# A change to a kernel

A Trainium2 kernel in raw Bass. Each change is traced through the code before it is run; then its result is given, and at the end why.

## The inputs

From the reference program:

~~~python
D_MODEL = 1024
BATCH = 1
SEQ = 512
DEPTH = 1
CHUNK = 64
N_META = 16
META_PAD = (CHUNK - N_META % CHUNK) % CHUNK
RMS_EPS = 1e-6
GLA_HEADS = 4
GLA_DK = D_MODEL // 8
GLA_DV = D_MODEL // 4
GLA_GATE_RANK = 16
GLA_GATE_NORM = 16.0
GLA_QK = GLA_HEADS * GLA_DK
GLA_VW = GLA_HEADS * GLA_DV
SSD_D_INNER = 2 * D_MODEL
SSD_HEADDIM = 64
SSD_HEADS = SSD_D_INNER // SSD_HEADDIM
SSD_GROUPS = 4
SSD_HPG = SSD_HEADS // SSD_GROUPS
SSD_STATE = 128
SSD_CONV = 4
SSD_BC = SSD_GROUPS * SSD_STATE
SSD_XBC = SSD_D_INNER + 2 * SSD_BC
PEER_HEADS = 8
PEER_N_KEYS = 128
PEER_N_EXPERTS = PEER_N_KEYS * PEER_N_KEYS
PEER_KEY_DIM = 256
PEER_HALF = PEER_KEY_DIM // 2
PEER_TOPK = 16
PEER_BLOCK = 256
IN_SPLITS = (GLA_QK, GLA_QK, GLA_VW, GLA_VW, GLA_GATE_RANK, SSD_D_INNER, SSD_XBC, SSD_HEADS, D_MODEL, D_MODEL)
IN_WIDTH = GLA_QK * 2 + GLA_VW * 2 + GLA_GATE_RANK + SSD_D_INNER + SSD_XBC + SSD_HEADS + 2 * D_MODEL
MIX_W = D_MODEL
HEAD_DIM = 64
ATTN_W = MIX_W // 2
def setup_inputs(seed=0):
    out = dict(first_inputs(seed))
    for name, value in second_inputs(seed + 1).items():
        if name != "x":
            out[name + "_2"] = value
    return out
def setup_inputs(seed=0):
    import zlib
    import numpy as np
    out = dict(_drawn_inputs(seed))
    spreads = {}
    factors = {'attn_sinks_2': 5.375,
     'mix_post_norm_2': 3.501,
     'ffn_pre_norm_2': 3.547,
     'conv_b_2': 6.953,
     'ffn_post_norm_2': 4.627}
    for name, (base, spread) in spreads.items():
        noise = np.random.default_rng([zlib.crc32(name.encode()), seed]).standard_normal(out[name].shape)
        drawn = base * np.exp(spread * noise) if base else spread * noise
        out[name] = __import__('jax').numpy.asarray(drawn.astype(out[name].dtype))
    for name, factor in factors.items():
        out[name] = (out[name] * factor).astype(out[name].dtype)
    return out
~~~

## The kernel

This version passes the check below. Parts that the changes do not touch are left out, as marked.

~~~python
from contextlib import ExitStack
import numpy as np
import concourse.bass as bass
from concourse import mybir
F32 = mybir.dt.float32
F32R = mybir.dt.float32r
U32 = mybir.dt.uint32
ALU = mybir.AluOpType
ACT = mybir.ActivationFunctionType
AX = mybir.AxisListType.X
P = 128
D = 1024
KD = D // P
SEQ = 512
META = 16
L = META + SEQ
NB = SEQ // P
CH = 64
EPS = 1e-6
RING = 4
GLA_HEADS, GLA_DK, GLA_DV, GATE_RANK = 4, 128, 256, 16
SSD_GROUPS, SSD_HPG, SSD_HD = 4, 8, 64
SSD_HEADS = SSD_GROUPS * SSD_HPG
PEER_HEADS, KEYS, TOPK = 8, 128, 16
# ... lines 25 to 32 left out
def places(widths):
    at, out = 0, {}
# ... lines 35 to 74 left out
class Core:
# ... lines 76 to 81 left out
    def sems(self, phase, names):
        self.in_use += [self.nc.alloc_semaphore(name=f"{phase}_{n}") for n in names.split()]
        return self.in_use[-len(names.split()):]
# ... lines 85 to 99 left out
def load_phase(k, name, pairs):
    (loaded,) = k.sems(name, "loaded")
# ... lines 102 to 107 left out
def store_phase(k, name, to, source):
    (stored,) = k.sems(name, "stored")
# ... lines 110 to 114 left out
def norm_phase(k, name, src, dst, weight, groups, tiles, n, add=None):
# ... lines 116 to 118 left out
    squared, square_used, summed, root, recip, scaled = k.sems(name, "squared square_used summed root recip scaled")
    with ExitStack() as ctx:
# ... lines 121 to 126 left out
        with nc.Block() as block:
# ... lines 128 to 156 left out
            def _(dve):
                nc.vector.memset(eps[:], EPS).then_inc(scaled, 1)
                done = 1
                for g in range(groups):
# ... lines 161 to 165 left out
                    for t in range(tiles):
                        m = g * tiles + t
                        if weight is None:
                            nc.vector.tensor_tensor(dst[:, m, :], src[:, m, :], rstd[:, g % 2, :],
                                                    ALU.mult).then_inc(scaled, 1)
                        else:
                            nc.vector.scalar_tensor_tensor(dst[:, m, :], src[:, m, :], weight[:, m:m + 1],
                                                           rstd[:, g % 2, :], ALU.mult, ALU.mult).then_inc(scaled, 1)
# ... lines 174 to 182 left out
def split_phase(k, name, src, pair, tiles):
    nc = k.nc
    high_done, low_done = k.sems(name, "high_done low_done")
    high, low = pair
    with nc.Block() as block:
# ... lines 188 to 192 left out
        def _(dve):
            for t in range(tiles):
                dve.wait_ge(high_done, t + 1)
                nc.vector.tensor_tensor(low[:, t, :], src[:, t, :], high[:, t, :].bitcast(F32), ALU.subtract).then_inc(low_done, 1)
def product_phase(k, name, w_dram, x, kt, mt, n, finish, dst=None, other=None, at=0, source=None, silu_from=None):
# ... lines 198 to 204 left out
    product, psum_read, gate_out, written, high_done, low_done = k.sems(
        name, "product psum_read gate_out written high_done low_done")
    x_high, x_low, x_low_pool = k.sems(name, "x_high x_low x_low_pool") if source is not None else (None,) * 3
    w_in = k.sems(name, " ".join(f"w_in{r}" for r in range(raws)))
    gated = finish in ("times_silu", "times_gate", "gate_add")
    func = {"silu": ACT.Silu, "times_silu": ACT.Silu, "times_gate": ACT.Sigmoid, "gate_add": ACT.Sigmoid}.get(finish, ACT.Copy)
    with ExitStack() as ctx:
        def sb(nm, shape, dt=F32):
            return ctx.enter_context(nc.sbuf_tensor(f"{name}_{nm}", shape, dt))
# ... lines 214 to 223 left out
        def split_source(engine, op, tiles, done):
            if source is not None:
                for t in tiles:
                    engine.wait_ge(x_high, t + 1)
                    op(x[1][:, t, :], source[:, t, :], x[0][:, t, :].bitcast(F32), ALU.subtract).then_inc(done, 1)
        with nc.Block() as block:
# ... lines 230 to 241 left out
            def _(pe):
# ... lines 243 to 246 left out
                with pe.Fori(0, mt // U) as g:
                    for r in range(U):
                        pe.wait_ge(low_done, g * U + (r + 1 + raws))
                        pe.wait_ge(psum_read, g * U + (r + 1))
                        for c in range(kt):
                            cols = slice(c * P, (c + 1) * P)
# ... lines 253 to 263 left out
            def finish_tile(dve, g, r):
# ... lines 265 to 268 left out
                elif gated:
                    dve.wait_ge(psum_read, m + (1 + per))
                    if finish == "gate_add":
                        nc.vector.tensor_tensor(temp2[:], temp[:, r % 2, :], flat(other, m), ALU.mult).then_inc(gate_out, 1)
# ... lines 273 to 275 left out
                    else:
                        nc.vector.tensor_tensor(flat(dst, m), flat(dst, m), temp[:, r % 2, :], ALU.mult).then_inc(gate_out, 1)
# ... lines 278 to 322 left out
def small_products_phase(k, name, hn, w_low, low, w_dt, dt_raw):
    nc = k.nc
    done, evicted = k.sems(name, "done evicted")
# ... lines 326 to 352 left out
def gla_phase(k, name, hn, low, gate_w, wq, wk, wv, o):
    nc = k.nc
    SC = GLA_DK ** -0.5
    (q_in, k_in, v_in, q_done, k_done, v_done, gate_done, gate_abs, gate_exp, gate_ln, lg_done, g_done, g_last, e_done, to_last,
     prod, kdt_done, att_done, kdt_ready, v_ready, kv_done, state, att_copy, att_ready, o_done, o_out, head_gate, cleared,
     high_done, low_done) = k.sems(
        name, "q_in k_in v_in q_done k_done v_done gate_done gate_abs gate_exp gate_ln lg_done g_done g_last e_done to_last prod "
              "kdt_done att_done kdt_ready v_ready kv_done state att_copy att_ready o_done o_out head_gate cleared high_done low_done")
    with ExitStack() as ctx:
        def sb(n, shape):
            return ctx.enter_context(nc.sbuf_tensor(f"{name}_{n}", shape, F32))
# ... lines 364 to 374 left out
        B = k.banks
# ... lines 376 to 379 left out
        def state_bank(c):
            if c == 0:
                return B[:, 1, 0:256]
            bank, at = 4 + 2 * ((c - 1) % 2) + (c - 1) // 4, ((c - 1) // 2 % 2) * 256
            return B[:, bank, at:at + 256]
        with nc.Block() as block:
# ... lines 386 to 398 left out
            def _(pe):
                pe.sem_inc(v_done, 1)
                pe.sem_inc(gate_done, 1)
                with pe.Fori(0, GLA_HEADS) as h:
# ... lines 403 to 408 left out
                    for i, sem in enumerate((q_done, k_done)):
# ... lines 410 to 422 left out
                    for b in range(NB + 1):
                        cols = block_cols(b) if b < NB else slice(0, P)
# ... lines 425 to 436 left out
                    for c in range(1, 9):
                        b, half = (c - 1) // 2, (c - 1) % 2
# ... lines 439 to 446 left out
                    for c in range(8):
                        b, half = (c - 1) // 2, (c - 1) % 2
                        rows = slice(0, META) if c == 0 else slice(half * CH, half * CH + CH)
# ... lines 450 to 500 left out
            def _(dve):
                nc.vector.memset(att[:], 0.0).then_inc(cleared, 1)
                dve.wait_ge(cleared, 1)
                with dve.Fori(0, GLA_HEADS) as h:
# ... lines 505 to 512 left out
                    nc.vector.scalar_tensor_tensor(lg[:], B[:, 6, :], 0.0, ab[:], ALU.min, ALU.subtract).then_inc(lg_done, 1)
# ... lines 514 to 521 left out
                    for to, bank, sc, e in ((qe, 0, SC, e_pos), (qn, 0, SC, e_neg), (kn, 2, 1.0, e_neg), (ke, 2, 1.0, e_pos),
# ... lines 523 to 525 left out
                        nc.vector.scalar_tensor_tensor(to[:].rearrange(two, h=2), B[:, bank:bank + 2, 0:264], sc,
                                                       e[:].rearrange(two, h=2), ALU.mult, ALU.mult).then_inc(prod, 1)
# ... lines 528 to 538 left out
                    for c in range(1, 8):
                        dve.wait_ge(state, h * 8 + c)
                        kv = state_bank(c)
                        nc.vector.scalar_tensor_tensor(S[:, c, :], S[:, c - 1, :], e_pos[:, META + c * CH - 1:META + c * CH],
                                                       kv, ALU.mult, ALU.add).then_inc(state, 1)
def ssd_prep_phase(k, name, dt, bias, a_log, acum, e_acum, to_end, e_total, e_total_m):
    nc = k.nc
    B = k.banks
    (biased, abs_done, u_done, v, neg, sums, diff, e_diff, exps) = k.sems(
# ... lines 548 to 550 left out
    with ExitStack() as ctx:
        def sb(nm):
            return ctx.enter_context(nc.sbuf_tensor(f"{name}_{nm}", [P, n], F32))
# ... lines 554 to 557 left out
        with nc.Block() as block:
            @block.vector
            def _(dve):
                done = [0]
                def step(ins):
                    ins.then_inc(v, 1)
                    done[0] += 1
                    dve.wait_ge(v, done[0])
# ... lines 566 to 579 left out
                nc.vector.scalar_tensor_tensor(a[:].rearrange("p (b n) -> p b n", n=SSD_HEADS), dt[:], -1.0,
                                               ea[:, 0:SSD_HEADS].unsqueeze(1).to_broadcast([P, NB + 1, SSD_HEADS]),
                                               ALU.mult, ALU.mult).then_inc(neg, 1)
# ... lines 583 to 587 left out
                nc.vector.tensor_tensor(to_end_f[:, 0:nx], B[:, 1, 0:nx], acum_f[:, 0:nx], ALU.subtract).then_inc(diff, 1)
                nc.vector.tensor_tensor(to_end_f[0:META, nx:n], B[0:META, 1, nx:n], acum_f[0:META, nx:n],
                                        ALU.subtract).then_inc(diff, 1)
# ... lines 591 to 593 left out
            def _(act):
# ... lines 595 to 602 left out
                for half in range(2):
                    nc.scalar.activation(e_total[:, half].rearrange(flat), B[:, 2 + half, 0:nx], ACT.Exp).then_inc(exps, 1)
# ... lines 605 to 617 left out
def ssd_phase(k, name, hn, w_xbc, conv, skip, dt, acum, e_acum, to_end, e_total, e_total_m, y, spare):
    nc = k.nc
    B = k.banks
    T, H, HD = 6, SSD_HPG, SSD_HD
    SIDE = {0: (0, 1), 1: (2, 3), 2: (4,)}
    LOW_AFTER = {1: (2,), 3: (3,), 4: (4, 5)}
    w_in = k.sems(name, "w_in0 w_in1 w_in2")
    (high_done, low_done, params, product, raw_out, tap, act_done, skipped, x_turned, x_used, b_turned, b_out, cb_done, diag, row_done,
     diff, absd, seg, m_ready, kv_done, decayed, state, inter_scaled, y_done, y_tok, y_turned, y_out, passed, passed_pool) = k.sems(
        name, "high_done low_done params product raw_out tap act_done skipped x_turned x_used b_turned b_out cb_done diag row_done "
              "diff absd seg m_ready kv_done decayed state inter_scaled y_done y_tok y_turned y_out passed passed_pool")
    with ExitStack() as ctx:
        def sb(n, shape):
            return ctx.enter_context(nc.sbuf_tensor(f"{name}_{n}", shape, F32))
# ... lines 632 to 649 left out
        with nc.Block() as block:
# ... lines 651 to 661 left out
            def _(pool):
# ... lines 663 to 669 left out
                with pool.Fori(0, SSD_GROUPS) as g:
# ... lines 671 to 684 left out
                    for j in range(4):
                        pool.wait_ge(act_done, g * T + j + 3)
                        pool.sem_inc(passed_pool, 1)
                        nc.gpsimd.tensor_scalar(xd[:, j, :], xc[:, 2 + j, :], dg[:, j:j + 1], None, ALU.mult).then_inc(skipped, 1)
# ... lines 689 to 691 left out
            def _(pe):
                pe.sem_inc(product, 2)
                pe.sem_inc(row_done, 2)
                with pe.Fori(0, SSD_GROUPS) as g:
                    def row_part(b):
# ... lines 697 to 701 left out
                        nc.tensor.matmul(B[r, 6 + b % 2, 0:H * n], k.const("same")[r, r] if b < NB else k.const("ones")[r, r],
                                         X[r, b % 2, 0:H * n], start=True, stop=True).then_inc(row_done, 1)
# ... lines 704 to 722 left out
                    for c in range(1, 9):
                        b, half = (c - 1) // 2, (c - 1) % 2
                        nc.tensor.matmul(B[half * CH:half * CH + CH, 3, b * CH:b * CH + CH], xc[:, 0, chunk_cols(c)],
# ... lines 726 to 738 left out
                    def state_part(c):
                        b, half = (c - 1) // 2, (c - 1) % 2
                        rr = meta if c == 0 else slice(half * CH, half * CH + CH)
# ... lines 742 to 760 left out
                    for b in range(NB + 1):
# ... lines 762 to 765 left out
                        for h in range(H):
# ... lines 767 to 785 left out
            def _(act):
                with act.Fori(0, SSD_GROUPS) as g:
# ... lines 788 to 790 left out
                    def decays(b):
                        r, n = (full, HD) if b < NB else (meta, META)
                        act.wait_ge(diff, g * 5 + b + 1)
                        nc.scalar.activation(M[r, b, 0:H * n], M[r, b, 0:H * n], ACT.Abs).then_inc(absd, 1)
                        act.wait_ge(absd, g * 5 + b + 1)
                        nc.scalar.activation(M[r, b, 0:H * n], M[r, b, 0:H * n], ACT.Exp, scale=-1.0).then_inc(seg, 1)
# ... lines 797 to 815 left out
            def _(dve):
# ... lines 817 to 824 left out
                with dve.Fori(0, SSD_GROUPS) as g:
                    def convolve(j):
# ... lines 827 to 830 left out
                        nc.vector.tensor_scalar(to, x, cw[:, j, 3:4], cw[:, j, 4:5], ALU.mult, ALU.add).then_inc(tap, 1)
                        for s in (1, 2, 3):
                            dve.wait_ge(tap, g * 24 + 4 * j + s + 1)
                            nc.vector.scalar_tensor_tensor(to[:, s:L], x[:, 0:L - s], cw[:, j, 3 - s:4 - s], to[:, s:L],
                                                           ALU.mult, ALU.add).then_inc(tap, 1)
                    def difference(b):
                        r, n = (full, HD) if b < NB else (meta, META)
                        dve.wait_ge(row_done, g * 5 + b + 3)
                        nc.vector.tensor_tensor(heads(M[r, b, 0:H * n], n), heads(B[r, 6 + b % 2, 0:H * n], n),
                                                of(acum, r, b, g, n), ALU.subtract).then_inc(diff, 1)
# ... lines 841 to 847 left out
                    for b in range(NB + 1):
# ... lines 849 to 853 left out
                        nc.vector.tensor_tensor(heads(M[r, b, 0:H * n], n), heads(M[r, b, 0:H * n], n),
                                                cb.unsqueeze(1).to_broadcast([r.stop, H, n]), ALU.mult).then_inc(m_ready, 1)
                    for b in range(NB + 1):
                        r = full if b < NB else meta
                        dve.wait_ge(x_turned, g * 5 + b + 1)
                        for to, by in ((xdt, dt), (xend, to_end)):
                            nc.vector.tensor_tensor(heads(to[r, b, :]), heads(B[r, 6 + b % 2, :]), of(by, r, b, g), ALU.mult
                                                    ).then_inc(x_used, 1)
                    def new_state(c):
                        b, half = (c - 1) // 2, (c - 1) % 2
# ... lines 864 to 868 left out
                        by = e_total[:, half, b, bass.ds(g * H, H)].unsqueeze(2).to_broadcast([P, H, HD])
                        nc.vector.tensor_tensor(heads(decay[:]), heads(S[:, (c - 1) % 4, :]), by, ALU.mult).then_inc(decayed, 1)
# ... lines 871 to 874 left out
                    def add_skip(b):
                        cols, n = (block_cols(b), P) if b < NB else (meta, META)
                        dve.wait_ge(skipped, g * 4 + 4)
                        dve.wait_ge(y_turned, g * 5 + b + 1)
                        nc.vector.tensor_tensor(y[:, bass.ds(g * 4, 4), cols], xd[:, :, cols],
                                                B[:, 4 + b % 2, 0:4 * n].rearrange("p (j n) -> p j n", j=4), ALU.add
                                                ).then_inc(y_out, 1)
                    for b in range(NB + 1):
# ... lines 883 to 887 left out
                        if b < NB:
                            nc.vector.tensor_tensor(heads(yt[r, b % 2, :]), heads(B[r, before, :]), of(e_acum, r, b, g), ALU.mult
# ... lines 890 to 895 left out
                            new_state(3 + 2 * b)
                        if b > 0:
                            add_skip(b - 1)
                        if b in (NB - 2, NB - 1):
                            split(g + 1, b - NB + 2)
                    add_skip(NB)
# ... lines 902 to 913 stand in the diff
    H, SIDES = PEER_HEADS, 2 * PEER_HEADS
    LOW = -3.0e38
    TILES = KEYS
    HALVES = 2 * NB
    GROUPS = HALF // PER
    STORES = 8
    KEYS_PART = KEYS // STORES
    (scored, scores_out, steps, passed, exp_need, exp_done, turned, chosen_out, hot_done, spread_done, copied,
     u_high, u_low, u_done, gelu, v_high, v_low, v_done, a_full, a_high, a_low, added) = k.sems(
        name, "scored scores_out steps passed exp_need exp_done turned chosen_out hot_done spread_done copied "
# ... lines 924 to 941 stand in the diff
        ah, al = sb("ah", [P, 2, SEQ], F32R), sb("al", [P, 2, SEQ], F32R)
        weights = picked[:, 2, :].rearrange("p (h n) -> p h n", h=H)
        iota, iota16 = k.const("iota"), k.const("iota16")
        def block_of(b):
            return slice(b * P, (b + 1) * P)
        with nc.Block() as program:
            @program.sync
            def _(sp):
                def store_part(half, part):
                    if part == 0:
                        sp.wait_ge(copied, (half + 1) * GROUPS)
                    r = slice(part * KEYS_PART, (part + 1) * KEYS_PART)
                    sp.dma_start(w_dram[r, :, half * HALF:(half + 1) * HALF].rearrange("i j n -> j i n"), out[:, r, :]
                                 ).then_inc(w_stored, 16)
                for t in range(TILES):
                    if t >= RING:
# ... lines 958 to 964 stand in the diff
                def others(g, r, base):
                    sp.dma_start(ws[:, r, :], w_dram[bass.ds(g * RING + r, 1)].rearrange("a p n -> (a p) n")).then_inc(ws_in[r], 16)
                    sp.dma_start(es[:, r, :], early[bass.ds(g * RING + r, 1)].rearrange("a p n -> (a p) n")).then_inc(es_in[r], 16)
                sp.wait_ge(chosen_out, NB)
                sp.wait_ge(w_stored, 16 * STORES * HALVES)
# ... lines 970 to 983 left out
            def _(pe):
                def score(b):
                    if b:
                        pe.wait_ge(scores_out, b)
                    for r in range(SIDES):
                        last = nc.tensor.matmul(B[:, 4 + r // 4, (r % 4) * KEYS:(r % 4 + 1) * KEYS], q[:, r, block_of(b)],
                                                keys[:, r, :], start=True, stop=True)
                    last.then_inc(scored, 1)
                def spread(n):
                    pe.wait_ge(hot_done, n + 1)
# ... lines 994 to 1001 stand in the diff
                    if b == 0:
                        pe.wait_ge(scores_out, NB)
                    else:
                        pe.wait_ge(chosen_out, b)
                    for j in range(3):
# ... lines 1007 to 1009 left out
                for t in range(TILES):
                    groups = spread_groups(t)
                    if groups and groups[0] % (2 * GROUPS) == 0:
                        turn(groups[0] // (2 * GROUPS))
                    pe.wait_ge(u_low, t + 1)
                    if t >= 2:
                        pe.wait_ge(gelu, t - 1)
                    for c in range(KD):
                        last = product3(nc, B[:, t % 2, :], [a[:, t % 2, c * P:(c + 1) * P] for a in (high, low)],
# ... lines 1019 to 1026 stand in the diff
                    order = range(2, KD + 2) if first else range(KD)
                    for c in order:
                        if first and c >= KD:
                            pe.wait_ge(gelu, TILES - 1 + c - KD)
                        m = c % KD
                        last = product3(nc, B[:, m, :], [a[:, t % 2, m * P:(m + 1) * P] for a in (high, low)],
                                        [a[:, t % 2, :] for a in (ah, al)], first, end)
                    last.then_inc(v_done, 1)
                pe.wait_ge(copied, HALVES * GROUPS)
# ... lines 1036 to 1049 left out
            def _(act):
                def scores_copy(b):
                    act.wait_ge(scored, b + 1)
                    nc.scalar.activation(q[:, :, block_of(b)], B[:, 4:8, :].rearrange("p a (r n) -> p (a r) n", n=KEYS), ACT.Copy
# ... lines 1054 to 1059 left out
                def copy_out(n):
                    act.wait_ge(spread_done, n + 1)
                    half = n // GROUPS
                    if n % GROUPS == 0 and half:
                        act.wait_ge(w_stored, 16 * STORES * half)
                    i = (n % GROUPS) * PER
                    nc.scalar.activation(out[:, :, i:i + PER], B[:, 2 + n % 2, :].rearrange("p (t n) -> p n t", t=PER), ACT.Copy
# ... lines 1067 to 1070 left out
                def choose(b):
                    act.wait_ge(turned, b + 1)
                    nc.scalar.activation(chosen[:, :, block_of(b)], B[:, 4, 0:3 * P].rearrange("p (a n) -> p a n", a=3), ACT.Copy
# ... lines 1074 to 1078 left out
                    nc.scalar.activation(A[:, t % 2, :], B[:, t % 2, :], ACT.Gelu_apprx_tanh).then_inc(gelu, 1)
                    act.wait_ge(gelu, t + 1)
                    act.dma_start(early[t], A[:, t % 2, :]).then_inc(a_stored[t % 2], 16)
                high_part(0)
                scores_copy(0)
                high_part(1)
# ... lines 1085 to 1093 stand in the diff
                    if t + 2 < TILES:
                        high_part(t + 2)
                    for n in groups[-1:]:
                        copy_out(n)
                    finish(t)
                    if 1 <= t + 1 < NB:
# ... lines 1100 to 1115 left out
            def _(pool):
                for t in range(TILES):
# ... lines 1118 to 1120 left out
                    nc.gpsimd.tensor_tensor(low[:, t % 2, :], raw[:, t % RING, :], high[:, t % 2, :].bitcast(F32), ALU.subtract
                                            ).then_inc(u_low, 1)
            @program.vector
            def _(dve):
                done = [0]
                def step(ins):
                    ins.then_inc(steps, 1)
                    done[0] += 1
# ... lines 1129 to 1164 stand in the diff
                                            ).then_inc(exp_need, 1)
                    pos_f = pos[:].rearrange("p h n -> p (h n)")
                    step(nc.vector.tensor_scalar(parts[:, 0, :], pos_f, 4, None, ALU.logical_shift_right))
                    step(nc.vector.tensor_scalar(parts[:, 1, :], pos_f, 15, None, ALU.bitwise_and))
                    settle()
                    step(nc.vector.tensor_copy(partsf[:], parts[:]))
                    settle()
                    for side in range(2):
                        step(nc.vector.tensor_tensor(hot, partsf[:, side, :].unsqueeze(2).to_broadcast([P, P, TOPK]),
                                                     iota16.unsqueeze(1).to_broadcast([P, P, TOPK]), ALU.is_equal))
                        settle()
                        h4 = hot.rearrange("p (h n) a -> p h n a", h=H)
                        step(nc.vector.tensor_tensor(h4, h4, idxf[:, side::2, :].unsqueeze(2).to_broadcast(square), ALU.mult))
                        settle()
                        step(nc.vector.tensor_reduce(picked[:, side, :], hot, AX, ALU.add))
                        settle()
                    dve.wait_ge(exp_done, b + 1)
                    step(nc.vector.tensor_reduce(total[:], weights, AX, ALU.add))
                    settle()
                    step(nc.vector.reciprocal(total[:], total[:]))
                    settle()
                    step(nc.vector.tensor_tensor(weights, weights, total[:].unsqueeze(2).to_broadcast([P, H, TOPK]), ALU.mult))
                    assert done[0] == SCORE_STEPS * (b + 1), done
                def one_hots(n):
                    if n >= 2:
                        dve.wait_ge(spread_done, n - 1)
                    four = slice(n * PER, (n + 1) * PER)
                    nc.vector.tensor_tensor(cols[:, n % 2], iota.unsqueeze(1).to_broadcast([P, PER, P]),
# ... lines 1193 to 1204 stand in the diff
                    dve.wait_ge(ws_in[r], g * 16 + 16)
                    dve.wait_ge(es_in[r], g * 16 + 16)
                    if first and r < 2:
                        dve.wait_ge(a_stored[r], 16 * TILES // 2)
                    else:
                        dve.wait_ge(a_low, g * RING + (r - 1))
                        dve.wait_ge(a_high, g * RING + (r - 1))
                    nc.vector.tensor_tensor(A[:, r % 2, :], es[:, r, :], ws[:, r, :], ALU.mult).then_inc(a_full, 1)
                    dve.wait_ge(v_high, g * RING + (r + 1))
                    nc.vector.tensor_tensor(low[:, r % 2, :], raw[:, r, :], high[:, r % 2, :].bitcast(F32), ALU.subtract
                                            ).then_inc(v_low, 1)
                    dve.wait_ge(a_high, g * RING + (r + 1))
                    nc.vector.tensor_tensor(al[:, r % 2, :], A[:, r % 2, :], ah[:, r % 2, :].bitcast(F32), ALU.subtract
# ... lines 1218 to 1226 left out
def keys_values_phase(k, name, x, w_dram, key, value):
    nc = k.nc
    B = k.banks
    done, out, high_done, low_done = k.sems(name, "done out high_done low_done")
    w_in = k.sems(name, "w_in0 w_in1")
    W = 2 * P
    PARTS = w_dram.shape[2] // W
    with ExitStack() as ctx:
        raw = ctx.enter_context(nc.sbuf_tensor(f"{name}_raw", [P, 2, KD, W], F32))
        w = [ctx.enter_context(nc.sbuf_tensor(f"{name}_{n}", [P, 2, KD, W], F32R)) for n in ("high", "low")]
        with nc.Block() as block:
# ... lines 1238 to 1244 left out
            def _(dve):
                for j in range(PARTS):
# ... lines 1247 to 1251 left out
                    nc.vector.tensor_tensor(w[1][:, j % 2], raw[:, j % 2], w[0][:, j % 2].bitcast(F32), ALU.subtract
# ... lines 1253 to 1269 left out
            def _(act):
                act.wait_ge(done, 1)
                nc.scalar.activation(key[:], B[:, 0, :], ACT.Copy).then_inc(out, 1)
                for j in range(PARTS):
                    act.wait_ge(done, j + 2)
                    n, at = (P, 0) if j == 0 else (W, P + (j - 1) * W)
                    for half in range(2):
                        nc.scalar.activation(value[:, 2 * half:2 * half + 2, at:at + n],
                                             B[:, 1 + 2 * j + half, 0:2 * n].rearrange("p (b n) -> p b n", b=2), ACT.Copy
                                             ).then_inc(out, 1)
def token_mixers_phase(k, name, q, key, value, sinks, out, rq, rkey, gate, rout):
    nc = k.nc
    B = k.banks
    SC, R_SC = A_HD ** -0.5, P ** -0.5
    (q_tile, scored, masked, max_done, exp_done, inv, normed, turned, turned_out, o_done, o_out, sunk) = k.sems(
        name, "q_tile scored masked max_done exp_done inv normed turned turned_out o_done o_out sunk")
    (rotated, cosd, sind, pair, outer, inner_done, att_ready, kz_turned, kz_copied, kv_done, state, v_head, ro_done, ro_out,
     mean_done, centred, squared, var_done, root, r_inv, r_normed, final) = k.sems(
# ... lines 1288 to 1292 left out
    with ExitStack() as ctx:
        def sb(n, shape):
            return ctx.enter_context(nc.sbuf_tensor(f"{name}_{n}", shape, F32))
# ... lines 1296 to 1315 left out
        with nc.Block() as program:
# ... lines 1317 to 1400 left out
            def _(dve):
                dve.sem_inc(masked, 2)
                nc.vector.memset(eps[:], EPS).then_inc(final, 1)
                with dve.Fori(0, R_HEADS) as t:
                    def scale(u):
# ... lines 1406 to 1409 left out
                        nc.vector.tensor_scalar(pr[:, u % 2, 0:n], pr[:, u % 2, 0:n], rinv[:, u:u + 1], None, ALU.mult
                                                ).then_inc(normed, 1)
                    def ret_rotate():
                        for i, (x, s) in enumerate(((rq, 1.0), (rkey, R_SC))):
                            nc.vector.scalar_tensor_tensor(tc[:, i, :], head(x, t), s, cos, ALU.mult, ALU.mult).then_inc(cosd, 1)
                        dve.wait_ge(rotated, t + 1)
                        for i, s in enumerate((1.0, R_SC)):
                            nc.vector.scalar_tensor_tensor(ts[:, i, :], B[:, 5 + i, :], s, sin, ALU.mult, ALU.mult).then_inc(sind, 1)
# ... lines 1418 to 1425 left out
                    def ret_inner():
                        dve.wait_ge(inner_done, t + 1)
                        nc.vector.tensor_tensor(att[:].rearrange(blocks, b=NB), B[:, 7, :].rearrange(blocks, b=NB),
                                                table("dintra", t), ALU.mult).then_inc(att_ready, 1)
                    def ret_states():
                        dve.wait_ge(kv_done, t + 1)
                        nc.vector.tensor_copy(S[:, 1, :], B[:, 6, 0:P]).then_inc(state, 1)
                        for b in (2, 3):
                            dve.wait_ge(state, t * 3 + b - 1)
                            decay = k.consts2[:, bass.ds(t + CONST2_AT["decay"][0], 1)]
                            nc.vector.scalar_tensor_tensor(S[:, b, :], S[:, b - 1, :], decay, B[:, 6, block(b - 1)],
                                                           ALU.mult, ALU.add).then_inc(state, 1)
                    def ret_centre():
                        dve.wait_ge(mean_done, t + 1)
                        nc.vector.scalar_tensor_tensor(cent[:], B[:, 5, :], -1.0 / P, o[:], ALU.mult, ALU.add).then_inc(centred, 1)
                    def ret_finish():
# ... lines 1442 to 1444 left out
                        nc.vector.tensor_tensor(cent[:], cent[:], std[:], ALU.mult).then_inc(r_normed, 1)
                        dve.wait_ge(r_normed, t + 1)
                        nc.vector.tensor_tensor(head(rout, t), cent[:], head(gate, t), ALU.mult).then_inc(final, 1)
                    after = {0: ret_rotate, 2: ret_inner, 4: ret_states, 6: ret_centre}
                    for u, (kv, b) in enumerate(UNITS):
# ... lines 1450 to 1454 left out
                        nc.vector.scalar_tensor_tensor(sc[:, u % 2, 1:1 + n], B[:, u % 2, 0:n], SC, band[:, 2 * P - n:2 * P],
                                                       ALU.mult, ALU.add).then_inc(masked, 1)
# ... lines 1457 to 1502 left out
def gated_conv_phase(k, name, x, source, w_dram, taps, y):
    nc = k.nc
    B = k.banks
    product, tap, gelu, y_full, y_high, y_done, high_done, low_done, x_high, x_low = k.sems(
        name, "product tap gelu y_full y_high y_done high_done low_done x_high x_low")
    w_in = k.sems(name, "w_in0 w_in1 w_in2 w_in3")
    with ExitStack() as ctx:
        def sb(n, shape, dt=F32):
            return ctx.enter_context(nc.sbuf_tensor(f"{name}_{n}", shape, dt))
# ... lines 1512 to 1514 left out
        with nc.Block() as block:
# ... lines 1516 to 1534 left out
            def _(dve):
# ... lines 1536 to 1541 left out
                with dve.Fori(0, 2 * FT // RING) as g:
                    for r in range(RING):
# ... lines 1544 to 1548 left out
                        nc.vector.tensor_scalar(to, a, weight(2), weight(3), ALU.mult, ALU.add).then_inc(tap, 1)
                        for s in (1, 2):
                            dve.wait_ge(tap, g * 3 * RING + (3 * r + s + 3 * RING))
                            nc.vector.scalar_tensor_tensor(to[:, s:SEQ], a[:, 0:SEQ - s], weight(2 - s), to[:, s:SEQ],
                                                           ALU.mult, ALU.add).then_inc(tap, 1)
                        if r % 2 == 1:
                            dve.wait_ge(gelu, g * 2 + (r // 2 + 1))
                            dve.wait_ge(tap, g * 3 * RING + (3 * r + 3 + 3 * RING))
                            nc.vector.tensor_tensor(conv[:, r, :], ge[:, r // 2, :], conv[:, r, :], ALU.mult).then_inc(y_full, 1)
                            dve.wait_ge(y_high, g * 2 + (r // 2 + 1))
                            high, low = (a[:, bass.ds(g * 2 + r // 2, 1), :].rearrange("p a n -> p (a n)") for a in y)
                            nc.vector.tensor_tensor(low, conv[:, r, :], high.bitcast(F32), ALU.subtract).then_inc(y_done, 1)
# ... lines 1561 to 1569 left out
            def _(act):
# ... lines 1571 to 1584 left out
                def turn(g, first):
                    for r in range(RING):
# ... lines 1587 to 1589 left out
                        part = high_part if r % 2 else gelu_part
# ... lines 1591 to 1599 left out
def rows(w):
# ... lines 1601 to 1648 left out
def pair_of(nc, ctx, name, tiles, n):
    return [ctx.enter_context(nc.sbuf_tensor(f"{name}_{part}", [P, tiles, n], F32R)) for part in ("high", "low")]
def first_mixer(k, d, h):
    nc = k.nc
    with ExitStack() as ctx:
        def sb(n, shape):
            return ctx.enter_context(nc.sbuf_tensor(n, shape, F32))
# ... lines 1656 to 1659 left out
        with ExitStack() as scan:
            def sb2(n, shape):
                return scan.enter_context(nc.sbuf_tensor(n, shape, F32))
# ... lines 1663 to 1667 left out
            with ExitStack() as inner:
                hn_full = inner.enter_context(nc.sbuf_tensor("hn_full", [P, KD, L], F32))
                w_low = inner.enter_context(nc.sbuf_tensor("w_low", [P, KD, GATE_RANK], F32))
# ... lines 1671 to 1686 left out
            for half in range(2):
                product_phase(k, f"ups{half}", d["w_up_ssd"], y_pair, KD, KD, SEQ, "add" if half else "copy", dst=mixed_x,
                              at=half * D, source=y_x[:, half * KD:(half + 1) * KD, :])
# ... lines 1690 to 1700 left out
def first_experts(k, d, hx):
    nc = k.nc
    with ExitStack() as ctx:
        def sb(n, shape):
            return ctx.enter_context(nc.sbuf_tensor(n, shape, F32))
# ... lines 1706 to 1721 left out
def second_block(k, d, x2):
    nc = k.nc
    with ExitStack() as ctx:
        def sb(n, shape):
            return ctx.enter_context(nc.sbuf_tensor(n, shape, F32))
# ... lines 1727 to 1729 left out
        with ExitStack() as inner:
            def sb2(n, shape):
                return inner.enter_context(nc.sbuf_tensor(n, shape, F32))
# ... lines 1733 to 1776 left out
~~~

## The check

Each version is built for the chip and then run in the instruction-level simulator with its race detector on. The run must end, and the outputs must be finite and agree with the reference within bounds. A version can fail by a data race, a semaphore race, a deadlock, NaN or inf, wrong values, a read of memory that it has not written, or a refusal by the build. The simulator fills memory that was never written with NaN and refuses most reads of bytes that still belong to an earlier tile. The race detector takes semaphore waits and drains, with what follows from them, as order. Queue order serves between TensorE's matmuls and transposes, except in the row-tile case below; on another engine it does not order a compute instruction's write after an earlier compute instruction's read, whatever the distance. It also counts as data races, when nothing orders them, two engines on one PSUM bank and 32-partition quadrant, reads included; two matmuls from different row tiles of one tiling mode into one bank and quadrant; and two Pool instructions in which different Q7 cores both read or both write the same 16 partitions, the cores being counted from each operand's start partition. A wait on an engine's compute instruction covers its earlier compute instructions. Most reads of SBUF or PSUM bytes last written under another tensor's name are refused, padding included.

## Change 1, to the kernel above

~~~diff
--- before.py
+++ after.py
@@ -902,12 +902,12 @@
 SCORE_STEPS = 5 * (2 * PEER_HEADS + PEER_HEADS) + 14
 HALF = 64
 PER = 4
-SPREAD_AT = [start + i for block in range(NB) for start in (12 + 26 * block, 22 + 26 * block) for i in range(HALF // (PER * 4))]
+SPREAD_AT = [start + i for block in range(NB) for start in (11 + 31 * block, 24 + 31 * block) for i in range(HALF // (PER * 2))]
 def spread_groups(t):
     if t not in SPREAD_AT:
         return []
     n = SPREAD_AT.index(t)
-    return [4 * n + i for i in range(4)]
+    return [2 * n + i for i in range(2)]
 def experts_phase(k, name, q, out, keys, hb, u, v, acc, early, w_dram, ws, es):
     nc = k.nc
     B = k.banks
@@ -924,18 +924,19 @@
               "u_high u_low u_done gelu v_high v_low v_done a_full a_high a_low added")
     raw_in, ws_in, es_in = (k.sems(name, " ".join(f"{n}_in{r}" for r in range(RING))) for n in ("raw", "ws", "es"))
     a_stored = k.sems(name, "a_stored0 a_stored1")
-    (w_stored,) = k.sems(name, "w_stored")
+    w_stored, w_split = k.sems(name, "w_stored w_split")
     with ExitStack() as ctx:
         def sb(n, shape, dt=F32):
             return ctx.enter_context(nc.sbuf_tensor(f"{name}_{n}", shape, dt))
         chosen = sb("chosen", [P, 3, SEQ])
         top, idx, idxf = sb("top", [P, SIDES, TOPK]), sb("idx", [P, SIDES, TOPK], U32), sb("idxf", [P, SIDES, TOPK])
-        cand, crest = sb("cand", [P, H, TOPK * TOPK]), sb("crest", [P, H, TOPK * TOPK])
+        cand = sb("cand", [P, H, TOPK * TOPK])
         best, pos = sb("best", [P, H, TOPK]), sb("pos", [P, H, TOPK], U32)
         parts, partsf = sb("parts", [P, 2, H * TOPK], U32), sb("partsf", [P, 2, H * TOPK])
-        hot = crest[:].rearrange("p h (n a) -> p (h n) a", a=TOPK)
+        hot = cand[:].rearrange("p h (n a) -> p (h n) a", a=TOPK)
         picked, total = sb("picked", [P, 3, H * TOPK]), sb("total", [P, H])
-        cols, rws = sb("cols", [P, 2, PER, P]), sb("rows", [P, 2, PER, P])
+        cols, rws = sb("cols", [P, 2, PER, P], F32R), sb("rows", [P, 2, PER, 2, P], F32R)
+        w_high, w_low = sb("w_high", [P, SEQ], F32R), sb("w_low", [P, SEQ])
         raw = sb("raw", [P, RING, KD * P])
         high, low = sb("high", [P, 2, KD * P], F32R), sb("low", [P, 2, KD * P], F32R)
         A = sb("A", [P, 2, SEQ])
@@ -958,7 +959,7 @@
                         sp.wait_ge(u_low, t - RING + 1)
                     sp.dma_start(raw[:, t % RING, :], u[t]).then_inc(raw_in[t % RING], 16)
                     for half in range(HALVES):
-                        last = SPREAD_AT[(half + 1) * GROUPS // 4 - 1]
+                        last = SPREAD_AT[(half + 1) * GROUPS // 2 - 1]
                         if last + 4 <= t < last + 8:
                             for part in (2 * (t - last - 4), 2 * (t - last - 4) + 1):
                                 store_part(half, part)
@@ -994,8 +995,9 @@
                     if n >= 2:
                         pe.wait_ge(copied, n - 1)
                     for i in range(PER):
-                        last = nc.tensor.matmul(B[:, 2 + n % 2, i * P:(i + 1) * P], cols[:, n % 2, i, :], rws[:, n % 2, i, :],
-                                                start=True, stop=True)
+                        for part in range(2):
+                            last = nc.tensor.matmul(B[:, 2 + n % 2, i * P:(i + 1) * P], cols[:, n % 2, i, :], rws[:, n % 2, i, part, :],
+                                                    start=(part == 0), stop=(part == 1))
                     last.then_inc(spread_done, 1)
                 def turn(b):
                     pe.wait_ge(steps, (b + 1) * SCORE_STEPS)
@@ -1019,8 +1021,8 @@
                                         [a[:, c, :] for a in hb], c == 0, c == KD - 1)
                         if c == KD - 1:
                             last.then_inc(u_done, 1)
-                        if groups and c % 2 == 1:
-                            spread(groups[c // 2])
+                        if groups and c % 4 == 3:
+                            spread(groups[c // 4])
                     if 1 <= t + 1 < NB:
                         score(t + 1)
                 def down(t, first, end):
@@ -1085,9 +1087,9 @@
                 for t in range(TILES):
                     groups = spread_groups(t)
                     for b in range(NB):
-                        if t == SPREAD_AT[b * 2 * GROUPS // 4] - 2:
+                        if t == SPREAD_AT[b * GROUPS] - 2:
                             softmax_exp(b)
-                        if t == SPREAD_AT[b * 2 * GROUPS // 4]:
+                        if t == SPREAD_AT[b * GROUPS]:
                             choose(b)
                     for n in groups[:-1]:
                         copy_out(n)
@@ -1129,36 +1131,35 @@
                 def settle():
                     dve.wait_ge(steps, done[0])
                     dve.sem_inc(passed, 1)
-                def sixteen(rows, values, spare_values, top_of, index_of):
+                def sixteen(rows, values, top_of, index_of):
                     for r in range(rows):
                         step(nc.vector.max(top_of(r)[:, 0:8], values(r)))
                     settle()
                     for r in range(rows):
                         step(nc.vector.max_index(index_of(r)[:, 0:8], top_of(r)[:, 0:8], values(r)))
-                    if spare_values is values:
-                        settle()
-                    for r in range(rows):
-                        step(nc.vector.match_replace(spare_values(r), top_of(r)[:, 0:8], values(r), LOW))
                     settle()
                     for r in range(rows):
-                        step(nc.vector.max(top_of(r)[:, 8:16], spare_values(r)))
+                        step(nc.vector.match_replace(values(r), top_of(r)[:, 0:8], values(r), LOW))
                     settle()
                     for r in range(rows):
-                        step(nc.vector.max_index(index_of(r)[:, 8:16], top_of(r)[:, 8:16], spare_values(r)))
+                        step(nc.vector.max(top_of(r)[:, 8:16], values(r)))
+                    settle()
+                    for r in range(rows):
+                        step(nc.vector.max_index(index_of(r)[:, 8:16], top_of(r)[:, 8:16], values(r)))
                     settle()
                 def route(b):
                     def score_rows(r):
                         return q[:, r, block_of(b)]
                     dve.wait_ge(scores_out, b + 1)
                     dve.sem_inc(passed, 1)
-                    sixteen(SIDES, score_rows, score_rows, lambda r: top[:, r, :], lambda r: idx[:, r, :])
+                    sixteen(SIDES, score_rows, lambda r: top[:, r, :], lambda r: idx[:, r, :])
                     step(nc.vector.tensor_copy(idxf[:], idx[:]))
                     square = [P, H, TOPK, TOPK]
                     step(nc.vector.tensor_tensor(cand[:].rearrange("p h (a c) -> p h a c", a=TOPK),
                                                  top[:, 0::2, :].unsqueeze(3).to_broadcast(square),
                                                  top[:, 1::2, :].unsqueeze(2).to_broadcast(square), ALU.add))
                     settle()
-                    sixteen(H, lambda r: cand[:, r, :], lambda r: crest[:, r, :], lambda r: best[:, r, :], lambda r: pos[:, r, :])
+                    sixteen(H, lambda r: cand[:, r, :], lambda r: best[:, r, :], lambda r: pos[:, r, :])
                     if b:
                         dve.wait_ge(chosen_out, b)
                     nc.vector.tensor_tensor(weights, best[:], best[:, :, 0:1].to_broadcast([P, H, TOPK]), ALU.subtract
@@ -1193,12 +1194,18 @@
                                             chosen[:, 1, four].unsqueeze(2).to_broadcast([P, PER, P]), ALU.is_equal)
                     for i in range(PER):
                         at = slice(n * PER + i, n * PER + i + 1)
-                        last = nc.vector.tensor_scalar(rws[:, n % 2, i, :], iota, chosen[:, 0, at], chosen[:, 2, at],
-                                                       ALU.is_equal, ALU.mult)
+                        for part, w in enumerate((w_high[:, at].bitcast(F32), w_low[:, at])):
+                            last = nc.vector.tensor_scalar(rws[:, n % 2, i, part, :], iota, chosen[:, 0, at], w,
+                                                           ALU.is_equal, ALU.mult)
                     last.then_inc(hot_done, 1)
                 for b in range(NB):
                     route(b)
                     dve.wait_ge(chosen_out, b + 1)
+                    nc.vector.tensor_copy(w_high[:, block_of(b)], chosen[:, 2, block_of(b)]).then_inc(w_split, 1)
+                    dve.wait_ge(w_split, 2 * b + 1)
+                    nc.vector.tensor_tensor(w_low[:, block_of(b)], chosen[:, 2, block_of(b)], w_high[:, block_of(b)].bitcast(F32),
+                                            ALU.subtract).then_inc(w_split, 1)
+                    dve.wait_ge(w_split, 2 * b + 2)
                     for n in range(b * 2 * GROUPS, (b + 1) * 2 * GROUPS):
                         one_hots(n)
                 def full_and_lows(g, r, first):
~~~

### Trace

1. Hunks in order.
- SPREAD_AT / spread_groups: starts become 11+31·block and 24+31·block, 8 tiles per start, two groups per tile in place of four.
- Allocations: semaphore w_split added; crest removed and hot now aliases cand; cols and rws become F32R, rws gains a part axis; w_high (F32R) and w_low are added, [P, SEQ].
- SP store timing: the index becomes (half+1)·GROUPS//2 − 1.
- PE spread: two accumulating matmuls per i into bank 2 + n % 2.
- PE tile loop: spread at c % 4 == 3.
- ACT loop: softmax_exp and choose are indexed by SPREAD_AT[b·GROUPS].
- DVE sixteen: in place on values, with one settle always present; route follows.
- DVE one_hots: two rws parts from w_high and w_low; the block loop splits the weights first.

2. The schedule table. NB = 4, HALF = 64, PER = 4, so GROUPS = 16, HALVES = 8, and HALF // (PER·2) = 8. The entries are 11..18, 24..31, 42..49, 55..62, 73..80, 86..93, 104..111, 117..124. That makes 64 entries with two groups each, 128 groups, equal to HALVES·GROUPS. The first trip, t = 11, gives groups 0 and 1; t = 42 has index 16 and gives 32 and 33; t = 124 has index 63 and gives 126 and 127. Every group is issued inside TILES = KEYS = 128.

3. Do PE and ACT agree with the table? On PE, `if groups and c % 4 == 3: spread(groups[c // 4])` fires at c = 3 (index 0) and c = 7 (index 1). `turn` fires where groups[0] % 32 == 0, at list indices 0, 16, 32, 48, which are t = 11, 42, 73, 104. ACT's `t == SPREAD_AT[b * GROUPS]` gives the same four tiles, with softmax_exp at 9, 40, 71, 102. These match.

4. Does the SP store timing still fit its loop? The lines are `last = SPREAD_AT[(half + 1) * GROUPS // 2 - 1]`, then `if last + 4 <= t < last + 8:`, inside `for t in range(TILES):`. The index is 8·(half+1) − 1.
- half 0: index 7, last = 18, stores at t = 22..25, two parts each, eight parts.
- half 3: index 31, last = 62, stores at 66..69.
- half 6: index 55, last = 111, stores at 115..118.
- half 7: index 63, last = 24 + 93 + 7 = 124, stores at t = 128..131.
The loop ends at t = 127, so the condition is never true for half 7. Before the change, last for half 7 was 22 + 78 + 3 = 103, with stores at 107..110.

5. Is half 7 stored somewhere else? The only printed call of store_part is the one in this loop. Its line numbers before the change run 956 to 964, and `def others` follows at once, with only its two loads and then `sp.wait_ge(chosen_out, NB)` and `sp.wait_ge(w_stored, 16 * STORES * HALVES)`. No line is missing between the loop and that wait. store_part is local to SP's function. Each part adds 16, so seven halves give 7·8·16 = 896, while the wait asks 16·8·8 = 1024. SP is the issuer, and an increment from lines 970 to 983 would lie behind this wait on the same queue.

6. What then stops? SP never issues the ws and es loads that follow through `others`. DVE in full_and_lows waits `dve.wait_ge(ws_in[r], g * 16 + 16)`, which gets no load; the down products then have no operand. The block cannot end. This does not depend on timing.

7. Can another engine hang earlier? ACT copy_out for half 7 begins at n = 112, t = 117, and waits w_stored ≥ 16·8·7 = 896. SP issues the last parts of half 6 at t = 118 after u_low ≥ 118 − 4 + 1 = 115. high_part(118) was issued at ACT's t = 116, so that u_low needs nothing behind the blocked copy_out. The store's own wait, copied ≥ 112, was met by t = 111. For half 1, n = 16 at t = 24 waits 128; SP at t = 25 needs u_low 22, likewise available. No cycle appears there.

8. PSUM in spread. Part 0 has start, part 1 has stop, on one 128-column range, before the next i starts. The page on PSUM says `first_mm` clears the bits of the whole bank and keeps its data; part 1 of each i follows its own start directly, so it finds its bits set and adds. The finished columns of earlier i keep their data. Bank reuse is held by `pe.wait_ge(copied, n - 1)`.

9. Does hot over cand lose data? sixteen ends with a settle after the last max_index on cand, so hot's first write follows it. The next route writes cand after the settle behind tensor_reduce of hot. The in-place match_replace follows the settle after max_index. The step count remains five per row, so the assertion over SCORE_STEPS holds: 5·24 + 14 unchanged.

10. New tensors: who writes them first? w_high and w_low columns of block b are written after `dve.wait_ge(chosen_out, b + 1)`, ordered through w_split 2b+1 and 2b+2, before one_hots reads them. Later blocks write other columns. w_high is rounded to F32R by the copy, and w_low holds the remainder; products with 0 or 1 put w_low into an F32R rws, which loses only low-order bits. rws slot reuse is closed by `dve.wait_ge(spread_done, n - 1)`, and hot_done comes from the last of the eight, which covers earlier DVE instructions.

11. Space: crest frees 8·256·4 = 8 KiB; rws grows 4 KiB, and w_high and w_low add 2 KiB each. Net zero. Operands of cols and rws are both F32R in the matmul.

12. Weighing. The one fault found is certain on every schedule: SP waits for 1024 on w_stored, which stops at 896, because the window of half 7 begins at tile 128. Nothing found earlier races or is refused. The forecast is a hang.

Verdict before the run: it deadlocks (chance of passing: 3 in 100).

### Result

The version deadlocked.

~~~text
DeadlockException: Deadlock detected!
simulate(): machine quiescent with 5 timeline(s) still parked — deadlock:
  The program has branches, so an instruction said to be still to come may never run.
  Core 0: SP is stuck at I-5992 (EventSemaphore, just before kernel.py:967): experts_w_stored (Sem186) is 896 and must be >= 1024. Everything found on this core that adds to it has run; SP I-5971 (DMACopy, kernel.py:955) is the last in program order.
  Core 0: PE is stuck at I-10790 (EventSemaphore, just before kernel.py:180): experts_v_low (Sem166) is 0 and must be >= 1. DVE I-14904 (TensorTensor, kernel.py:1221) would add 1, but comes 2 instructions after I-14901, where DVE is stuck; 7 more instructions would add to it.
  Core 0: ACT is stuck at I-12430 (EventSemaphore, just before kernel.py:1109): experts_raw_in0 (Sem172) is 512 and must be >= 528. SP I-5996 (DMACopy, kernel.py:975) would add 16, but comes 3 instructions after I-5992, where SP is stuck; 1 more instruction would add to it.
  Core 0: PL is stuck at I-15015 (EventSemaphore, just after kernel.py:1123): barrier_Pool_Activation_PE_DVE_SP_gather (Sem96) is 0 and must be >= 4. SP I-15012 (Drain) would add 1, but comes 42 instructions after I-5992, where SP is stuck; 59 more instructions would add to it.
  Core 0: DVE is stuck at I-14901 (EventSemaphore, just before kernel.py:1219): experts_ws_in0 (Sem176) is 0 and must be >= 16. SP I-5993 (DMACopy, kernel.py:967) would add 16, but comes 1 instruction after I-5992, where SP is stuck; 1 more instruction would add to it.
~~~

## Trying a fix

Step 4 found this fault, and steps 5 and 6 followed it. In the message, SP's `experts_w_stored` at 896 of 1024 is step 5's missing half 7; the waits of PE, ACT, PL and DVE follow from it. A repair must issue those eight parts after tile 127's load.

~~~diff
--- before.py
+++ after.py
@@ -964,4 +964,6 @@
                             for part in (2 * (t - last - 4), 2 * (t - last - 4) + 1):
                                 store_part(half, part)
+                for part in range(STORES):
+                    store_part(HALVES - 1, part)
                 def others(g, r, base):
                     sp.dma_start(ws[:, r, :], w_dram[bass.ds(g * RING + r, 1)].rearrange("a p n -> (a p) n")).then_inc(ws_in[r], 16)
~~~

The eight added stores bring w_stored to 1024. Part 0 waits for copied 128; all 128 u loads are already issued, so ACT's high_part calls and the copies at tile 124 can finish. The loop never stores half 7, so nothing is stored twice. ACT's wait for 896 precedes these increments through copied. No space is added. What remains is the risk of a wrong value or race in the down pass, which the hang hid. Chance of passing: 88 in 100.

The patched version passed the check.

The pass confirms that the eight added stores end the hang and that the rest of the change holds in the simulator; the patched version was not run on a chip. The patch cures the fault and keeps the whole change. It gives up spreading half 7's stores over four tiles of the loop. "A repair must issue" is too strong: earlier starts in `SPREAD_AT`, with the last entry at 120 or below, would fit the window.

## Why change 1 failed

A wait for at least a count passes only if the program issues increments that add up to it. Before the change the same window stood here, but the last entry was 22 + 26·3 + 3 = 103, so the loop covered it. A chip would hang too (not run): the issuing sequencer would wait for increments of DMAs that the program never issues.

The trace in hindsight. The forecast of a hang was right, and steps 4 and 5 decided it. The result settles step 7's search for an earlier cycle, since `w_stored` reached 896 and so all of half 6 was stored. Step 5's remark on lines 970 to 983 concerned left-out lines; the message agrees with it, as everything found that adds to the semaphore had run.

To carry over. When a change moves a schedule table inside a fixed loop, evaluate every action keyed to an offset from one of its entries: here the work at `last + 4` to `last + 7` must lie below TILES or be issued after the loop, and the increments issued must reach the count of the final wait.
